# A change to a kernel

A Trainium2 kernel in raw Bass. Each change is traced through the code before it is run; then its result is given, and at the end why.

## The inputs

From the reference program:

~~~python
D_MODEL = 1024
BATCH = 1
SEQ = 512
DEPTH = 2
DEC_BATCH = 1
DEC_SEQ = 64
PAST_LEN = 512
CHUNK = 64
CONV_WIDTH = 3
D_CONV = D_MODEL
N_HEADS = 8
QK_NOPE = 128
QK_ROPE = 64
QK_DIM = QK_NOPE + QK_ROPE
V_DIM = D_MODEL // N_HEADS
Q_LORA = 384
KV_LORA = 256
D_FF = 4 * D_MODEL
ROPE_THETA = 10000.0
EPS = 1e-6
Q_BLOCK = 128
SM_SCALE = QK_DIM ** -0.5
NEG_INF = -1e30
OFF_C = D_CONV
OFF_X = 2 * D_CONV
OFF_Q = 3 * D_CONV
OFF_KV = OFF_Q + Q_LORA
OFF_PE = OFF_KV + KV_LORA
OFF_GA = OFF_PE + QK_ROPE
OFF_GB = OFF_GA + D_MODEL
D_IN = OFF_GB + D_MODEL
kernel_name = "hybrid_shortconv_mla_stream_step"
_drawn_inputs = setup_inputs
def setup_inputs(seed: int = 0) -> dict:
    key = jax.random.key(seed)
    ks = jax.random.split(key, 24)
    f32 = jnp.float32
    def nrm(k, shape, scale):
        return jax.random.normal(k, shape, f32) * scale
    def gain(k, n):
        return 1.0 + 0.05 * jax.random.normal(k, (DEPTH, n), f32)
    return {
        "x_prompt": nrm(ks[0], (BATCH, SEQ, D_MODEL), 1.0),
        "x_sample": nrm(ks[1], (DEC_BATCH, DEC_SEQ, D_MODEL), 1.0),
        "cache_ckv": nrm(ks[2], (DEPTH, DEC_BATCH, PAST_LEN, KV_LORA), 1.0),
        "cache_kpe": nrm(ks[3], (DEPTH, DEC_BATCH, PAST_LEN, QK_ROPE), 1.0),
        "state_conv": nrm(ks[4], (DEPTH, DEC_BATCH, CONV_WIDTH - 1, D_CONV), 1.0),
        "w_in": nrm(ks[5], (DEPTH, D_MODEL, D_IN), D_MODEL ** -0.5),
        "conv_w": nrm(ks[6], (DEPTH, CONV_WIDTH, D_CONV), CONV_WIDTH ** -0.5),
        "w_uq": nrm(ks[7], (DEPTH, Q_LORA, N_HEADS * QK_DIM), Q_LORA ** -0.5),
        "w_uk": nrm(ks[8], (DEPTH, KV_LORA, N_HEADS * QK_NOPE), KV_LORA ** -0.5),
        "w_uv": nrm(ks[9], (DEPTH, KV_LORA, N_HEADS * V_DIM), KV_LORA ** -0.5),
        "w_o": nrm(ks[10], (DEPTH, D_MODEL, D_MODEL), D_MODEL ** -0.5),
        "w1": nrm(ks[11], (DEPTH, D_MODEL, D_FF), D_MODEL ** -0.5),
        "w2": nrm(ks[12], (DEPTH, D_FF, D_MODEL), D_FF ** -0.5),
        "g_pre_mix": gain(ks[13], D_MODEL),
        "g_post_mix": gain(ks[14], D_MODEL),
        "g_pre_ffn": gain(ks[15], D_MODEL),
        "g_post_ffn": gain(ks[16], D_MODEL),
        "g_q": gain(ks[17], Q_LORA),
        "g_kv": gain(ks[18], KV_LORA),
    }
def setup_inputs(seed=0):
    import zlib
    import numpy as np
    out = dict(_drawn_inputs(seed))
    spreads = {}
    factors = {'g_q': 8.0}
    for name, (base, spread) in spreads.items():
        noise = np.random.default_rng([zlib.crc32(name.encode()), seed]).standard_normal(out[name].shape)
        drawn = base * np.exp(spread * noise) if base else spread * noise
        out[name] = __import__('jax').numpy.asarray(drawn.astype(out[name].dtype))
    for name, factor in factors.items():
        out[name] = (out[name] * factor).astype(out[name].dtype)
    return out
~~~

## The kernel

This version passes the check below. Parts that the changes do not touch are left out, as marked.

~~~python
from contextlib import ExitStack
import numpy as np
import concourse.bass as bass
from concourse import mybir
F32 = mybir.dt.float32
F32R = mybir.dt.float32r
ALU = mybir.AluOpType
ACT = mybir.ActivationFunctionType
AXX = mybir.AxisListType.X
AXXY = mybir.AxisListType.XY
P = 128
D = 1024
DEPTH = 2
# ... lines 14 to 17 left out
HEADS = 8
# ... lines 19 to 21 left out
DFF = 4 * D
# ... lines 23 to 28 left out
GROUPS = DFF // 512
WARM = 27
N_P1, N_HEAD, N_WO, N_GRP = 6, 5, 8, 4
NB = N_P1 + N_HEAD * HEADS + N_WO + 2 * N_GRP * GROUPS
FIRST_PAIR = 2
# ... lines 34 to 36 left out
SLOT_HD = [1, 2, 3, 0, 4]
# ... lines 38 to 45 left out
def n_w1(g, j):
    return NBC + 4 * (g - FIRST_PAIR) + j if g >= FIRST_PAIR else n_wo(8) + 4 * g + j
# ... lines 48 to 55 left out
def slots_pair(g, p):
    return EARLY if g == 2 or (g, p) == (GROUPS - 1, 1) else LATE
# ... lines 58 to 61 left out
def ffn_loads():
# ... lines 63 to 66 left out
    for g in range(3, GROUPS - 1):
        order += [("pair", g, 1, 0), ("pair", g, 1, 1)]
        if g < GROUPS - 2:
# ... lines 70 to 73 left out
        if g < GROUPS - 2:
# ... lines 75 to 78 left out
    for block in order:
        if block[0] == "pair":
            s = slots_pair(block[1], block[2])[block[3]]
        else:
            s = (slot_w1 if block[0] == "w1" else slot_w2)(block[1], block[2])
        uses[s] += 1
        use_of[block] = uses[s]
# ... lines 86 to 90 left out
    return USE_OF["w2", g, j]
def pair_landed(L, g, p, i):
# ... lines 93 to 98 stand in the diff
WO_A = [R3 + m for m in range(8)]
WO_B = [R3 + m for m in range(8, 16)]
# ... lines 101 to 112 left out
def r_pair(g, p, i):
    return R5 + 7 * pair_no(0, g, p) + i
# ... lines 115 to 123 left out
STEPS = GROUPS - 2
# ... lines 125 to 156 left out
def square_slots():
    slots, users = {}, {}
# ... lines 159 to 163 left out
        slots[value] = len(used) % n, used[-n] if len(used) >= n else None
        used.append(value)
    return slots
SQ_SLOTS = square_slots()
# ... lines 168 to 185 left out
class Plan:
    def __init__(self, nc, ctx):
# ... lines 188 to 191 left out
        def semaphore(name):
            return ctx.enter_context(nc.semaphore(name))
# ... lines 194 to 223 left out
        self.ring_full = semaphore("ring_full")
        self.ring_free = semaphore("ring_free")
        self.w2_full = semaphore("w2_full")
        self.w2_free = semaphore("w2_free")
        self.ones_made = semaphore("ones_made")
        self.sum_hi = semaphore("sum_hi")
# ... lines 230 to 301 left out
        self.f_hi = semaphore("f_hi")
        self.f_lo = semaphore("f_lo")
# ... lines 304 to 310 stand in the diff
        self.pair_lo = semaphore("pair_lo")
        self.latents_stored = semaphore("latents_stored")
# ... lines 313 to 316 left out
        self.slots = [self.slot0, self.slot1, self.slot2, self.slot3, self.slot4, self.slot5, self.slot6, self.slot7]
        self.x_landed = [self.x_landed0, self.x_landed1, self.x_landed2, self.x_landed3,
                         self.x_landed4, self.x_landed5, self.x_landed6, self.x_landed7]
    def memory(self):
# ... lines 321 to 329 left out
        def split(name, shape, raw=False):
# ... lines 331 to 333 left out
            if not raw:
# ... lines 335 to 353 left out
        p1 = mark[0]
# ... lines 355 to 414 left out
        slots = mark[0]
# ... lines 416 to 422 left out
        self.ft, self.ff = put("ft", [P, 2, NH]), put("ff", [P, 2, NH])
# ... lines 424 to 426 left out
        def at(name, offset, shape, dt=F32):
# ... lines 428 to 437 left out
        self.u1, self.u2 = at("pair_u1", sums + tile + row, [P, NH]), at("pair_u2", sums + tile + 2 * row, [P, NH])
        assert p1 + 3 * tile + 3 * row <= shared and sums + tile + 3 * row <= slots
        assert small_at + 3 * tile <= clear
    def mixed(self, t, k):
        lo, raw = (self.ml[t], self.mraw[t]) if t < 3 or k < 3 else (self.ml_end, self.mraw_end)
# ... lines 443 to 448 left out
    def half_slot(self, s, i):
        cs = slice(512 * i, 512 * (i + 1))
        hi, lo, raw = self.slot(s)
        return hi[:, cs], lo[:, cs], raw[:, cs]
    def slot(self, s):
        if s < 5:
            return self.wh[:, s, :], self.wl[:, s, :], self.wraw[:, s, :]
        return self.w8h[:, s - 5, :], self.w8l[:, s - 5, :], self.w8raw[:, s - 5, :]
# ... lines 457 to 462 left out
def full(L, idx):
    return L * RING + (idx + 1)
# ... lines 465 to 468 left out
def w2_filled(L, g, k):
    return L * W2N + (16 * w2_step(g) + k + 1)
# ... lines 471 to 499 left out
def f_ready(L, g, half):
    return f_at(L, g, half, 2 if g >= FIRST_PAIR and half == 1 else 3)
# ... lines 502 to 515 left out
class Own:
    def __init__(self, dve, sem, base):
        self.dve, self.sem, self.base, self.n = dve, sem, base, 0
    def step(self, ins):
        ins.then_inc(self.sem, 1)
        self.n += 1
    def wait(self, back=0):
# ... lines 523 to 526 left out
def program(nc, x_in, consts, tables, blocks, small, uv, cache_t, cache_n, cache_pe,
            x_out, kv_out, kpe_out, conv_out):
    with ExitStack() as ctx:
# ... lines 530 to 536 stand in the diff
def loads(nc, block, pl, x_in, consts, tables, blocks, small, uv, cache_t, cache_n, cache_pe, x_out):
    @block.sync
    def _(sp):
        def slot_load(L, n, s):
            sp.dma_start(pl.slot(s)[2], blocks[L * NB + n]).then_inc(pl.slots[s], 16)
        def x_load(i, half):
            two = slice(2 * i, 2 * i + 2)
            sp.dma_start(pl.x[:, two, cols(half)], x_in[:, two, cols(half)]).then_inc(pl.x_landed[4 * half + i], 16)
        def even_small(L, p):
            both = small[L * 5 + p]
            values = pl.sraw[:, SV:SPE].rearrange("p (c h d) -> p c h d", c=CC, h=2)
            sp.dma_start(pl.sraw[:, 0:SKT], both[:, 0:UV]).then_inc(pl.small_landed, 16)
            sp.dma_start(pl.sraw[:, SKT:SV], both[:, UKT:UPE]).then_inc(pl.small_landed, 16)
            for h in range(2):
                of_h = both[:, SWE * h + UV:SWE * h + UKT].rearrange("p (c d) -> p c d", c=CC)
                sp.dma_start(values[:, :, h, :], of_h).then_inc(pl.small_landed, 16)
            sp.dma_start(pl.sraw[:, SPE:SME], both[:, UPE:SWE]).then_inc(pl.small_landed, 16)
        def odd_small(L, p):
            of_h = small[L * 5 + p][:, SWE:SWE + SWO]
            sp.dma_start(pl.sraw[:, 0:SKT], of_h[:, 0:UV]).then_inc(pl.small_landed, 16)
            sp.dma_start(pl.sraw[:, SKT:SMO], of_h[:, UKT:UPE]).then_inc(pl.small_landed, 16)
        first = pl.slot(SLOT_P1[0])[2]
        sp.dma_start(pl.consts[:, C_EPS:], consts[:, C_EPS:]).then_inc(pl.consts_landed, 16)
        x_load(0, 0)
        sp.dma_start(first[:, 0:512], blocks[0][:, 0:512]).then_inc(pl.first_landed, 16)
        x_load(1, 0)
        sp.dma_start(first[:, 512:1024], blocks[0][:, 512:1024]).then_inc(pl.slots[SLOT_P1[0]], 16)
# ... lines 564 to 567 left out
        sp.dma_start(pl.consts[:, 0:C_EPS], consts[:, 0:C_EPS]).then_inc(pl.ones_landed, 16)
# ... lines 569 to 573 left out
        for L in range(DEPTH):
            if L > 0:
                for b, j in ((0, 0), (1, 0), (2, 1), (3, 2), (4, 2), (5, 3)):
                    sp.wait_ge(pl.w2_full, w2_block_done(L - 1, GROUPS - 1, j))
                    slot_load(L, b, SLOT_P1[b])
                sp.wait_ge(pl.s_valued, L * 4)
# ... lines 580 to 582 left out
            sp.wait_ge(pl.row_sum, 2 * L + 1)
            sp.dma_start(pl.cos[:, :], tables[0]).then_inc(pl.tables_landed, 16)
            sp.dma_start(pl.sin[:, :], tables[1]).then_inc(pl.tables_landed, 16)
            for i, b in ((2, 0), (1, 2), (4, 4)):
                sp.wait_ge(pl.ring_full, full(L, r_p1(1, b)))
                slot_load(L, n_head(0, i), SLOT_HD[i])
            for p in range(HEADS // 2):
                for e in range(2):
                    for i in range(N_HEAD):
                        if i == 2:
                            sp.wait_ge(pl.absorbed, L * HEADS + p * 2 + (e + 1))
                            if e == 0:
                                odd_small(L, p)
                            elif p < HEADS // 2 - 1:
                                even_small(L, p + 1)
                            else:
                                sp.dma_start(pl.sraw[:, 0:SMV], small[L * 5 + HEADS // 2][:, 0:SMV]) \
                                    .then_inc(pl.small_landed, 16)
                        if p * 2 + e == HEADS - 1 and i == 2:
                            sp.dma_start(pl.ctraw[:, :, 0:PAST], cache_t[L]).then_inc(pl.cache_landed, 16)
                            for rows in (slice(0, ROPE), slice(ROPE, P)):
                                sp.dma_start(pl.kcraw[rows, 0:PAST], cache_pe[L]).then_inc(pl.cache_landed, 16)
                            sp.wait_ge(pl.scored, (L + 1) * HEADS * KT)
                            sp.dma_start(pl.naraw[:, :, :], cache_n[L]).then_inc(pl.nat_landed, 16)
                        sp.wait_ge(pl.ring_full, p * 20 + full(L, r_hd(e, i, 1)))
                        sp.dma_start(pl.slot(SLOT_HD[i])[2], blocks[L * NB + p * 10 + (n_head(e + 1, i))]) \
                            .then_inc(pl.slots[SLOT_HD[i]], 16)
            sp.wait_ge(pl.merged, L * HEADS + HEADS)
            for m in range(5, 8):
                slot_load(L, n_wo(m), SLOT_WO[m])
            sp.wait_ge(pl.s_valued, L * 4 + 2)
            sp.dma_start(pl.sraw[:, 0:SMV], uv[L]).then_inc(pl.small_landed, 16)
            def after_w1(g, j):
                sp.wait_ge(pl.ring_full, full(L, r_w1(g, 1, j)))
            def after_w2(g, j):
                sp.wait_ge(pl.w2_full, w2_block_done(L, g, j))
            def after_pair(g, p, i):
                sp.wait_ge(pl.ring_full, full(L, r_pair(g, p, i)))
            def w1_load(g, j):
                slot_load(L, n_w1(g, j), slot_w1(g, j))
# ... lines 623 to 629 stand in the diff
                    w1_load(g, j)
            for g in range(2):
                for j in range(4):
                    after_w1(g, j)
# ... lines 634 to 647 stand in the diff
            w2_load(2, 1)
            after_pair(2, 1, 6)
# ... lines 650 to 673 stand in the diff
            w2_load(7, 0)
            after_pair(7, 0, 6)
            w2_load(6, 1)
            w2_load(6, 2)
            after_pair(7, 1, 4)
            w2_load(7, 1)
            w2_load(6, 3)
            after_pair(7, 1, 6)
            w2_load(7, 2)
            w2_load(7, 3)
        sp.wait_ge(pl.x_new, x_new(DEPTH - 1, "post_a", KC - 1))
        sp.dma_start(x_out[:, :, cols(0)], pl.x[:, :, cols(0)]).then_inc(pl.x_stored, 16)
        for i, (m0, m1) in enumerate(TAIL_MOVED):
# ... lines 687 to 695 stand in the diff
        pool.sem_inc(pl.pv_read, 1)
        def key_rope(L, half):
            cs, n = cols(half), 2 * L + half
            pool.wait_ge(pl.key_swapped, n + 1)
            if half == 1:
                pool.wait_ge(pl.key_roped, n)
            nc.gpsimd.tensor_tensor(pl.rope1_t[:, :], pl.kpe[:, cs], pl.cos[:, cs], ALU.mult) \
                .then_inc(pl.key_turned, 1)
            nc.gpsimd.tensor_tensor(pl.rope1_s[:, half, :], pl.rope1_s[:, half, :], pl.sin[:, cs], ALU.mult) \
                .then_inc(pl.key_turned, 1)
            pool.wait_ge(pl.key_turned, 3 * n + 2)
            nc.gpsimd.tensor_tensor(pl.rope1_t[:, :], pl.rope1_t[:, :], pl.rope1_s[:, half, :], ALU.add) \
                .then_inc(pl.key_turned, 1)
            pool.wait_ge(pl.key_turned, 3 * n + 3)
            pool.wait_ge(pl.rooted, root(L, ("rx_a", "rx_b")[half]))
            nc.gpsimd.tensor_tensor(pl.kpe[:, cs], pl.rope1_t[:, :], pl.rx[:, cs], ALU.mult) \
                .then_inc(pl.key_roped, 1)
        for L in range(DEPTH):
# ... lines 714 to 719 stand in the diff
                .then_inc(pl.tail_moved, 1)
def scalar_engine(nc, block, pl, x_in, x_out, kv_out, kpe_out, conv_out):
    act = nc.scalar
    @block.scalar
    def _(eng):
        def weight_hi(L, n, s, use):
            eng.wait_ge(pl.slots[s], (L * SLOT_USES[s] + use) * 16)
            hi, _, raw = pl.slot(s)
            act.activation(hi, raw, ACT.Copy).then_inc(pl.weights_hi, 1)
# ... lines 729 to 736 left out
        def square_of(src, value, slot, first):
            if value in SQ_SLOTS:
                _, last_user = SQ_SLOTS[value]
                if last_user:
                    eng.wait_ge(pl.summed, last_user + 2)
                act.activation(slot, src, ACT.Square).then_inc(pl.squared, 1)
# ... lines 743 to 752 left out
        def ring_root(dst, L, idx):
            eng.wait_ge(pl.ring_full, full(L, idx))
# ... lines 755 to 770 left out
        def next_norm(L, name, m, half, col, new, part=None):
# ... lines 772 to 792 left out
        hi, _, raw = pl.slot(SLOT_P1[0])
        eng.wait_ge(pl.first_landed, 16)
        act.activation(hi[:, 0:512], raw[:, 0:512], ACT.Copy).then_inc(pl.first_hi, 1)
        first_hi(2)
        first_hi(3)
        eng.wait_ge(pl.slots[SLOT_P1[0]], 16)
        act.activation(hi[:, 512:1024], raw[:, 512:1024], ACT.Copy).then_inc(pl.weights_hi, 1)
        for m in range(4, KC):
            first_hi(m)
        hi, _, raw = pl.slot(SLOT_P1[1])
# ... lines 803 to 810 left out
        for L in range(DEPTH):
# ... lines 812 to 902 left out
            for p in range(HEADS // 2):
                for e in range(2):
# ... lines 905 to 908 left out
                    def next_weight(i):
# ... lines 910 to 912 left out
                        hi, _, raw = pl.slot(s)
# ... lines 914 to 1079 left out
            def w2_hi(g, j):
                weight_hi(L, n_w2(g, j), slot_w2(g, j), use_w2(g, j))
# ... lines 1082 to 1088 left out
            def hidden_hi(g, half, j):
# ... lines 1090 to 1093 left out
                ft = pl.ft[:, j % 2, :]
                act.activation(ft, pl.ring[:, bank(L, idx), 0:NH], ACT.Relu).then_inc(pl.ring_free, 1)
                eng.wait_ge(pl.ring_free, freed(L, idx))
                act.activation(pl.fh[:, g % 2, j, cols(half)], ft, ACT.Square).then_inc(pl.f_hi, 1)
# ... lines 1098 to 1139 left out
            def mix_hi(out, src, made):
                eng.wait_ge(pl.mix_made, 21 * L + made)
# ... lines 1142 to 1145 left out
            def pair_f(g, p, i, read):
                which, half = PAIR_TILES[i]
                j, ft, ff = 2 * p + which, pl.ft[:, i % 2, :], pl.ff[:, i % 2, :]
                eng.wait_ge(pl.ring_free, freed(L, r_pair(g, p, read)))
                eng.wait_ge(pl.f_lo, f_at(L, g, half, j) - 2)
                act.activation(ft, ft, ACT.Relu).then_inc(pl.pair_relu, 1)
                eng.wait_ge(pl.pair_relu, 4 * pair_no(L, g, p) + i + 1)
                act.activation(ff, ft, ACT.Square).then_inc(pl.pair_square, 1)
                act.activation(pl.f_tile(g, j, half)[0], ft, ACT.Square).then_inc(pl.f_hi, 1)
# ... lines 1155 to 1162 left out
            def first_copy(g, p):
                eng.wait_ge(pl.ring_full, full(L, r_pair(g, p, 0)))
                eng.wait_ge(pl.ring_free, freed(L, r_pair(g, p, -1)))
                act.activation(pl.u1[:, :], pl.ring[:, bank(L, r_pair(g, p, 0)), 0:NH], ACT.Copy) \
                    .then_inc(pl.ring_free, 1)
            def block_hi(g, p):
                s = slots_pair(g, p)[0]
                eng.wait_ge(pl.slots[s], pair_landed(L, g, p, 0))
                act.activation(pl.slot(s)[0], pl.slot(s)[2], ACT.Copy).then_inc(pl.pair_hi, 1)
            def half_hi(g, p):
                s = slots_pair(g, p)[1]
# ... lines 1174 to 1188 stand in the diff
            normed_hi(4, 0, 17)
            mix_hi(pl.mh[1][:, :, :], pl.mraw[1][:, :, :], 18)
            mix_hi(pl.mh[2][:, :, :], pl.mraw[2][:, :, :], 19)
            mix_hi(pl.mh[3][:, 0:3, :], pl.mraw[3][:, :, :], 20)
# ... lines 1193 to 1199 stand in the diff
            pair_c21(2, 0)
# ... lines 1201 to 1218 stand in the diff
            w2_hi(2, 1)
            w2_hi(2, 2)
            block_hi(3, 1)
            pair_c21(3, 0)
            pair_c22(3, 0)
            pair_c12(3, 0)
# ... lines 1225 to 1231 stand in the diff
                    block_hi(g, 1)
                    pair_c21(g, 0)
# ... lines 1234 to 1242 stand in the diff
                    w2_hi(g, 1)
                block_hi(g + 1, 0)
                pair_c21(g, 1)
# ... lines 1246 to 1264 stand in the diff
            w2_hi(6, 1)
            w2_hi(6, 2)
# ... lines 1267 to 1269 left out
            w2_hi(7, 1)
            w2_hi(6, 3)
            w2_hi(7, 2)
            w2_hi(7, 3)
            def post_square(half, m):
                eng.wait_ge(pl.w2_free, w2_freed(L, GROUPS - 1, 8 * half + m))
# ... lines 1276 to 1320 left out
    at = SUM_AT[name]
# ... lines 1322 to 1324 left out
    at = (0, 128, 512, 1024)[t]
# ... lines 1326 to 1333 left out
    at = 512 * (t % 2)
# ... lines 1335 to 1338 left out
    at = 512 * (half + (1 - e))
    return pl.att[:, at:at + NH]
def value_tiles(pl, two):
    at = (1536, 0)[two]
# ... lines 1343 to 1345 left out
def vector_engine(nc, block, pl):
    dve = nc.vector
    @block.vector
    def _(eng):
        def minus(out, a, hi):
            return dve.tensor_tensor(out, a, hi.bitcast(F32), ALU.subtract)
        def weight_lo(L, n, s):
            eng.wait_ge(pl.weights_hi, L * NBC + (n + 1))
            hi, lo, raw = pl.slot(s)
# ... lines 1355 to 1363 left out
        def residual(own, half, post, pre, value, between=None):
# ... lines 1365 to 1377 left out
        def add(value, ss, sq):
# ... lines 1379 to 1407 left out
        def first_part(b, k, sem):
            hi, lo, raw = pl.slot(SLOT_P1[b])
# ... lines 1410 to 1429 left out
        own = Own(eng, pl.dve_own, 0)
        for L in range(DEPTH):
# ... lines 1432 to 1559 left out
            for p in range(HEADS // 2):
                for e in range(2):
# ... lines 1562 to 1571 left out
                    def next_weight(i):
                        n = n_head(e, 4) if i == 0 else n_head(e + 1, i - 1)
                        eng.wait_ge(pl.weights_hi, L * NBC + p * 10 + (n + 1))
                        hi, lo, raw = pl.slot(SLOT_HD[4 if i == 0 else i - 1])
# ... lines 1576 to 1847 left out
            def hidden01(g, half, j):
                ft, ff = pl.ft[:, j % 2, :], pl.ff[:, j % 2, :]
                eng.wait_ge(pl.ring_free, freed(L, r_w1(g, half, j)))
                dve.tensor_tensor(ff, ft, ft, ALU.mult).then_inc(pl.f_made, 1)
# ... lines 1852 to 1854 left out
            def ff_factor(half, name):
                dst = pl.rx2[:, cols(half)]
                eng.wait_ge(pl.sum_full, sum_at(L, name))
                dve.tensor_scalar(dst, sum_tile(pl, name), 1.0 / D, EPS, ALU.mult, ALU.add).then_inc(pl.ff_read, 1)
# ... lines 1859 to 1862 left out
            def w2_out(g, k):
                m, half = w2_place(g, k)
                eng.wait_ge(pl.w2_full, w2_filled(L, g, k))
                src, dst = pl.att[:, 512 * (k % 4):512 * (k % 4) + NH], pl.my[:, m, cols(half)]
                if g == 0:
                    dve.tensor_tensor(dst, src, pl.rx2[:, cols(half)], ALU.mult).then_inc(pl.w2_free, 1)
                else:
                    dve.tensor_tensor(dst, src, dst, ALU.add).then_inc(pl.w2_free, 1)
# ... lines 1871 to 1912 left out
            def normed_x(k0, half):
                cs = cols(half)
                eng.wait_ge(pl.rooted, root(L, ("ff_a", "ff_b")[half]))
                for k in range(k0, k0 + 4):
                    dve.scalar_tensor_tensor(out=pl.xlraw[:, k, cs], in0=pl.x[:, k, cs], scalar=pl.gain(L, G_FF + k),
                                             in1=pl.rx[:, cs], op0=ALU.mult, op1=ALU.mult).then_inc(pl.mix_made, 1)
            def x_raw(k0, half, n=4):
                return pl.xlraw[:, k0:k0 + n, cols(half)]
            def difference(out, a, b, made):
                eng.wait_ge(pl.mix_made, 21 * L + made)
                dve.tensor_tensor(out, a, b, ALU.subtract).then_inc(pl.mix_made, 1)
            def mix_lo(out, raw, high, made, hi):
                eng.wait_ge(pl.mix_made, 21 * L + made)
                eng.wait_ge(pl.mix_hi, 8 * L + hi)
                minus(out, raw, high).then_inc(pl.mix_lo, 1)
# ... lines 1928 to 1969 stand in the diff
                eng.wait_ge(pl.ring_full, full(L, r_pair(g, p, i)))
            def ring_read(g, p, i):
                eng.wait_ge(pl.ring_free, freed(L, r_pair(g, p, i)))
            def f_done(g, p, i):
                which, half = PAIR_TILES[i]
                j = 2 * p + which
                eng.wait_ge(pl.pair_square, 4 * pair_no(L, g, p) + i + 1)
# ... lines 1977 to 1979 left out
            def pair_c11(g, p):
                ring_ready(g, p, 1)
                ring_read(g, p, 0)
# ... lines 1983 to 1989 stand in the diff
                dve.tensor_tensor(pl.u2[:, :], pl.u1[:, :], ring_of(g, p, 3), ALU.add).then_inc(pl.ring_free, 1)
# ... lines 1991 to 2002 stand in the diff
                dve.tensor_tensor(pl.ft[:, 1, :], pl.u1[:, :], ring_of(g, p, 6), ALU.add).then_inc(pl.ring_free, 1)
            def pair_out(g, p, w2_g, w2_j):
                if w2_g < GROUPS - 2:
# ... lines 2006 to 2010 left out
                if w2_g < GROUPS - 2:
                    w2_lo(w2_g, w2_j + 1)
                pair_c21(g, p)
                pair_c22(g, p)
# ... lines 2015 to 2035 stand in the diff
            w2_out(0, 1)
            difference(pl.mraw[0][:, :, :], x_raw(0, 1), x_raw(0, 0), 8)
            normed_x(4, 1)
            w2_out(0, 2)
            normed_x(4, 0)
            w2_out(0, 3)
            difference(pl.mraw[1][:, :, :], x_raw(4, 1), pl.mraw[0][:, :, :], 13)
            w2_out(0, 4)
            difference(pl.mraw[2][:, :, :], x_raw(4, 1), x_raw(0, 1), 13)
            normed_lo(0, 0, 9, 1)
            w2_out(0, 5)
            difference(pl.mraw[3][:, :, :], x_raw(4, 0, 3), pl.mraw[1][:, 0:3, :], 18)
            difference(pl.mraw_end[:, :, :], x_raw(7, 0, 1), pl.mraw[1][:, 3:4, :], 18)
            w2_out(0, 6)
# ... lines 2050 to 2066 stand in the diff
            mix_lo(pl.ml_end[:, :, :], pl.mraw_end[:, :, :], pl.mh[3][:, 3:4, :], 21, 8)
            pair_c11(2, 0)
# ... lines 2069 to 2071 left out
            pair_u2(2, 0)
            pair_c21(2, 0)
# ... lines 2074 to 2107 stand in the diff
            w2_lo(2, 0)
            pair_u1(3, 0)
# ... lines 2110 to 2121 left out
            for g in range(4, GROUPS - 1):
                pair_out(g, 0, g - 1, 2)
# ... lines 2124 to 2145 stand in the diff
            w2_lo(7, 0)
            pair_u1(7, 1)
# ... lines 2148 to 2158 left out
            def last_out(half, m):
                w2_out(GROUPS - 1, 8 * half + m)
# ... lines 2161 to 2207 left out
def tensor_engine(nc, block, pl):
# ... lines 2209 to 2223 left out
    def _(eng):
# ... lines 2225 to 2250 left out
        for _ in range(WARM):
            pe.matmul(pl.ring[:, 3, 0:NH], pl.clear[:, 0:P], pl.clear[:, P:P + NH], start=True, stop=True)
        for L in range(DEPTH):
            def block_half(at, idx, s, half, weight=None, x_ready=None, k0=0, k1=KC):
# ... lines 2255 to 2258 left out
                hi, lo, _ = pl.slot(s)
# ... lines 2260 to 2267 left out
            def blocks_together(half, todo, x_ready, after=None):
                def part(idx, s, k0, k1):
                    hi, lo, _ = pl.slot(s)
# ... lines 2271 to 2497 left out
            def w1(g, half, j, ready=None):
                weight = lo_made(L, n_w1(g, j)) if half == 0 else None
                block_half(0, r_w1(g, half, j), slot_w1(g, j), half, weight, ready)
            def w2_part(out, g, m, half, first, last):
# ... lines 2502 to 2505 left out
                hi, lo, _ = pl.slot(slot_w2(g, m // 2))
# ... lines 2507 to 2514 left out
            def w2_blocks(g, two):
                for k in range(8 * two, 8 * two + 8):
# ... lines 2517 to 2525 stand in the diff
                    return lambda k: pl.mixed(t, k)[0:2]
                def product(i, weight, x_of):
                    eng.wait_ge(pl.ring_free, may_fill(L, r_pair(g, p, i)))
                    out = pl.ring[:, bank(L, r_pair(g, p, i)), 0:NH]
                    hi, lo, _ = weight
                    for k in range(4):
                        w = slice(k * P, (k + 1) * P)
# ... lines 2533 to 2551 stand in the diff
                out = w2_bank(g, k)
                w2_part(out, g, m, half, True, False)
                w2_part(out, g + 1, m, half, False, True).then_inc(pl.w2_full, 1)
# ... lines 2555 to 2611 left out
def kernel(x_prompt, x_sample, cache_ckv, cache_kpe, state_conv, w_in, conv_w, w_uq, w_uk, w_uv, w_o, w1, w2,
# ... lines 2613 to 2625 left out
    for L in range(DEPTH):
        at = C_GAIN + L * NG
# ... lines 2628 to 2639 left out
    blocks = np.zeros((DEPTH * NB + 1, P, 1024), np.float32)
    def block(n, w):
        blocks[n] = per_feature(w).reshape(P, 1024)
# ... lines 2643 to 2647 left out
    for L in range(DEPTH):
# ... lines 2649 to 2665 left out
    for L in range(DEPTH):
# ... lines 2667 to 2702 left out
~~~

## The check

Each version is built for the chip and then run in the instruction-level simulator with its race detector on. The run must end, and the outputs must be finite and agree with the reference within bounds. A version can fail by a data race, a semaphore race, a deadlock, NaN or inf, wrong values, a read of memory that it has not written, or a refusal by the build. The simulator fills memory that was never written with NaN and refuses most reads of bytes that still belong to an earlier tile.

## Change 1, to the kernel above

~~~diff
--- before.py
+++ after.py
@@ -93,6 +93,8 @@
     return 16 * (L * SLOT_USES[slots_pair(g, p)[i]] + USE_OF["pair", g, p, i])
 def pair_no(L, g, p):
     return L * PAIRS + 2 * (g - FIRST_PAIR) + p
+def based(L, g, p):
+    return 16 * (pair_no(L, g, p) + 1)
 P1_ORDER = [(half, b) for half in range(2) for b in range(6)]
 HD0 = len(P1_ORDER)
 R3 = HD0 + 10 * HEADS
@@ -304,7 +306,13 @@
         self.mix_made = semaphore("mix_made")
         self.mix_hi = semaphore("mix_hi")
         self.mix_lo = semaphore("mix_lo")
-        self.pair_sum = semaphore("pair_sum")
+        self.left_based = semaphore("left_based")
+        self.left_first = semaphore("left_first")
+        self.sum1_based = semaphore("sum1_based")
+        self.sum4_based = semaphore("sum4_based")
+        self.sum1_made = semaphore("sum1_made")
+        self.sum2_made = semaphore("sum2_made")
+        self.sum4_made = semaphore("sum4_made")
         self.pair_relu = semaphore("pair_relu")
         self.pair_square = semaphore("pair_square")
         self.pair_hi = semaphore("pair_hi")
@@ -530,7 +538,7 @@
         pl = Plan(nc, ctx)
         block = ctx.enter_context(nc.Block())
         loads(nc, block, pl, x_in, consts, tables, blocks, small, uv, cache_t, cache_n, cache_pe, x_out)
-        key_rotation(nc, block, pl)
+        rotation_and_sums(nc, block, pl, blocks)
         scalar_engine(nc, block, pl, x_in, x_out, kv_out, kpe_out, conv_out)
         vector_engine(nc, block, pl)
         tensor_engine(nc, block, pl)
@@ -623,7 +631,40 @@
             def w2_load(g, j):
                 slot_load(L, n_w2(g, j), slot_w2(g, j))
             def pair_load(g, p, i):
-                slot_load(L, n_w1(g, 2 * p + i), slots_pair(g, p)[i])
+                s = slots_pair(g, p)[i]
+                if i == 0:
+                    slot_load(L, n_w1(g, 2 * p), s)
+                else:
+                    sp.dma_start(pl.half_slot(s, 1)[2], quarter(g, 2 * p + 1, 1)).then_inc(pl.slots[s], 16)
+            def quarter(g, j, k):
+                return blocks[L * NB + n_w1(g, j)][:, 512 * k:512 * (k + 1)]
+            def left_base(g, p):
+                left = pl.slot(slots_pair(g, p)[2])[2].rearrange("p (b k) -> p b k", b=2)
+                if pair_no(L, g, p) > 0:
+                    sp.wait_ge(pl.left_first, 16 * pair_no(L, g, p))
+                a11 = quarter(g, 2 * p, 0).unsqueeze(1).broadcast_to([P, 2, 512])
+                sp.dma_start(left, a11).then_inc(pl.left_based, 16)
+            def sum1_base(g, p):
+                if pair_no(L, g, p) > 0:
+                    sp.wait_ge(pl.sum1_made, 16 * pair_no(L, g, p))
+                sp.dma_start(pl.half_slot(slots_pair(g, p)[3], 0)[2], quarter(g, 2 * p + 1, 0)) \
+                    .then_inc(pl.sum1_based, 16)
+            def sum4_base(g, p):
+                if pair_no(L, g, p) > 0:
+                    sp.wait_ge(pl.sum4_made, 16 * pair_no(L, g, p))
+                sp.dma_start(pl.half_slot(slots_pair(g, p)[3], 1)[2], quarter(g, 2 * p, 1)) \
+                    .then_inc(pl.sum4_based, 16)
+            def next_couple(g, p, g1, p1):
+                after_pair(g, p, 1)
+                pair_load(g1, p1, 0)
+                after_pair(g, p, 3)
+                left_base(g1, p1)
+                after_pair(g, p, 4)
+                pair_load(g1, p1, 1)
+                after_pair(g, p, 5)
+                sum1_base(g1, p1)
+                after_pair(g, p, 6)
+                sum4_base(g1, p1)
             for g in range(2):
                 for j in range(4):
                     sp.wait_ge(pl.ring_full, full(L, WO_B[4 * g + j]))
@@ -634,14 +675,18 @@
                     w2_load(g, j)
             after_w2(0, 0)
             pair_load(2, 0, 0)
+            left_base(2, 0)
             after_w2(0, 1)
             pair_load(2, 0, 1)
-            after_pair(2, 0, 1)
-            pair_load(2, 1, 0)
-            after_pair(2, 0, 4)
-            pair_load(2, 1, 1)
+            sum1_base(2, 0)
+            sum4_base(2, 0)
+            next_couple(2, 0, 2, 1)
             pair_load(3, 0, 0)
             pair_load(3, 0, 1)
+            after_w2(0, 3)
+            left_base(3, 0)
+            sum1_base(3, 0)
+            sum4_base(3, 0)
             after_pair(2, 1, 1)
             w2_load(2, 0)
             after_pair(2, 1, 4)
@@ -650,24 +695,25 @@
             w2_load(2, 2)
             w2_load(2, 3)
             for g in range(3, GROUPS - 1):
-                after_pair(g, 0, 1)
-                pair_load(g, 1, 0)
-                after_pair(g, 0, 4)
-                pair_load(g, 1, 1)
+                next_couple(g, 0, g, 1)
                 for j in range(2):
                     after_w2(g - 1, j)
                     if g < GROUPS - 2:
                         w2_load(g, j)
                     else:
                         pair_load(g + 1, 1, j)
-                after_pair(g, 1, 1)
-                pair_load(g + 1, 0, 0)
-                after_pair(g, 1, 4)
-                pair_load(g + 1, 0, 1)
+                next_couple(g, 1, g + 1, 0)
+                after_w2(g - 1, 2)
                 if g < GROUPS - 2:
-                    for j in range(2, 4):
-                        after_w2(g - 1, j)
-                        w2_load(g, j)
+                    w2_load(g, 2)
+                else:
+                    left_base(g + 1, 1)
+                after_w2(g - 1, 3)
+                if g < GROUPS - 2:
+                    w2_load(g, 3)
+                else:
+                    sum1_base(g + 1, 1)
+                    sum4_base(g + 1, 1)
             after_pair(7, 0, 1)
             w2_load(6, 0)
             after_pair(7, 0, 4)
@@ -687,9 +733,24 @@
             sp.wait_ge(pl.tail_moved, i + 1)
             sp.dma_start(x_out[:, m0:m1, cols(1)], pl.x[:, m0:m1, cols(1)]).then_inc(pl.x_stored, 16)
         sp.wait_ge(pl.x_stored, 16 * (1 + len(TAIL_MOVED) + len(TAIL_ADDED)))
-def key_rotation(nc, block, pl):
+def rotation_and_sums(nc, block, pl, blocks):
     @block.gpsimd
     def _(pool):
+        def weight_sums(L, g, p):
+            s, at = slots_pair(g, p), based(L, g, p)
+            a21, a22 = (blocks[L * NB + n_w1(g, 2 * p + 1)][:, 512 * k:512 * (k + 1)] for k in range(2))
+            left, sum2 = pl.slot(s[2])[2], pl.half_slot(s[2], 0)[2]
+            sum1, sum4 = (pl.half_slot(s[3], k)[2] for k in range(2))
+            pool.wait_ge(pl.left_based, at)
+            pool.dma_start(left.rearrange("p (b k) -> p b k", b=2), a21.unsqueeze(1).broadcast_to([P, 2, 512]),
+                           accum_op=ALU.add).then_inc(pl.left_first, 16)
+            pool.wait_ge(pl.sum1_based, at)
+            pool.dma_start(sum1, a22, accum_op=ALU.add).then_inc(pl.sum1_made, 16)
+            pool.wait_ge(pl.left_first, at)
+            pool.dma_start(sum2, a22, accum_op=ALU.add).then_inc(pl.sum2_made, 16)
+            pool.wait_ge(pl.sum2_made, at)
+            pool.wait_ge(pl.sum4_based, at)
+            pool.dma_start(sum4, sum2, accum_op=ALU.add).then_inc(pl.sum4_made, 16)
         pool.sem_inc(pl.ring_free, 4)
         pool.sem_inc(pl.w2_free, 4)
         pool.sem_inc(pl.summed, 2)
@@ -714,6 +775,9 @@
             pool.wait_ge(pl.tables_landed, L * 32 + 32)
             key_rope(L, 0)
             key_rope(L, 1)
+            for g in range(FIRST_PAIR, GROUPS):
+                for p in range(2):
+                    weight_sums(L, g, p)
         for i, (m0, m1) in enumerate(TAIL_MOVED):
             pool.wait_ge(pl.tail_factored, i + 1)
             nc.gpsimd.tensor_tensor(pl.x[:, m0:m1, cols(1)], pl.x[:, m0:m1, cols(1)], pl.last[:, m0:m1, :], ALU.add) \
@@ -1174,15 +1238,15 @@
                 hi, _, raw = pl.half_slot(s, 1)
                 eng.wait_ge(pl.slots[s], pair_landed(L, g, p, 1))
                 act.activation(hi, raw, ACT.Copy).then_inc(pl.pair_hi, 1)
-            def sum_hi(g, p, made, i, k):
-                hi, _, raw = pl.half_slot(slots_pair(g, p)[i], k)
-                eng.wait_ge(pl.pair_sum, 4 * pair_no(L, g, p) + made)
+            def left_hi(g, p):
+                hi, _, raw = pl.slot(slots_pair(g, p)[2])
+                eng.wait_ge(pl.sum2_made, based(L, g, p))
                 act.activation(hi, raw, ACT.Copy).then_inc(pl.pair_hi, 1)
-            def sums_hi(g, p):
-                sum_hi(g, p, 1, 2, 0)
-                sum_hi(g, p, 2, 3, 0)
-                sum_hi(g, p, 3, 2, 1)
-                sum_hi(g, p, 4, 3, 1)
+            def right_hi(g, p):
+                hi, _, raw = pl.slot(slots_pair(g, p)[3])
+                eng.wait_ge(pl.sum1_made, based(L, g, p))
+                eng.wait_ge(pl.sum4_made, based(L, g, p))
+                act.activation(hi, raw, ACT.Copy).then_inc(pl.pair_hi, 1)
             normed_hi(0, 0, 4)
             mix_hi(pl.mh[0][:, :, :], pl.mraw[0][:, :, :], 9)
             normed_hi(4, 1, 13)
@@ -1193,7 +1257,8 @@
             mix_hi(pl.mh[3][:, 3:4, :], pl.mraw_end[:, :, :], 21)
             block_hi(2, 0)
             half_hi(2, 0)
-            sums_hi(2, 0)
+            left_hi(2, 0)
+            right_hi(2, 0)
             first_copy(2, 0)
             pair_c11(2, 0)
             block_hi(2, 1)
@@ -1201,18 +1266,17 @@
             pair_c22(2, 0)
             pair_c12(2, 0)
             half_hi(2, 1)
-            sums_hi(2, 1)
             block_hi(3, 0)
             half_hi(3, 0)
-            sum_hi(3, 0, 1, 2, 0)
+            left_hi(2, 1)
+            right_hi(2, 1)
             first_copy(2, 1)
-            sum_hi(3, 0, 2, 3, 0)
-            sum_hi(3, 0, 3, 2, 1)
-            sum_hi(3, 0, 4, 3, 1)
             pair_c11(2, 1)
             pair_c21(2, 1)
+            left_hi(3, 0)
             pair_c22(2, 1)
             pair_c12(2, 1)
+            right_hi(3, 0)
             first_copy(3, 0)
             w2_hi(2, 0)
             pair_c11(3, 0)
@@ -1225,7 +1289,6 @@
             w2_hi(2, 3)
             for g in range(3, GROUPS - 1):
                 if g > 3:
-                    w2_hi(g - 1, 2)
                     first_copy(g, 0)
                     pair_c11(g, 0)
                     w2_hi(g - 1, 3)
@@ -1234,9 +1297,10 @@
                     pair_c22(g, 0)
                     pair_c12(g, 0)
                 half_hi(g, 1)
-                sums_hi(g, 1)
                 if g < GROUPS - 2:
                     w2_hi(g, 0)
+                left_hi(g, 1)
+                right_hi(g, 1)
                 first_copy(g, 1)
                 pair_c11(g, 1)
                 if g < GROUPS - 2:
@@ -1246,19 +1310,20 @@
                 pair_c22(g, 1)
                 pair_c12(g, 1)
                 half_hi(g + 1, 0)
-                sums_hi(g + 1, 0)
+                if g < GROUPS - 2:
+                    w2_hi(g, 2)
+                left_hi(g + 1, 0)
+                right_hi(g + 1, 0)
             block_hi(7, 1)
             half_hi(7, 1)
-            sum_hi(7, 1, 1, 2, 0)
             first_copy(7, 0)
-            sum_hi(7, 1, 2, 3, 0)
-            sum_hi(7, 1, 3, 2, 1)
-            sum_hi(7, 1, 4, 3, 1)
             pair_c11(7, 0)
             w2_hi(6, 0)
             pair_c21(7, 0)
+            left_hi(7, 1)
             pair_c22(7, 0)
             pair_c12(7, 0)
+            right_hi(7, 1)
             first_copy(7, 1)
             w2_hi(7, 0)
             pair_c11(7, 1)
@@ -1928,42 +1993,18 @@
             def normed_lo(k0, half, made, hi):
                 at = (slice(0, P), slice(k0, k0 + 4), cols(half))
                 mix_lo(pl.xl[at], pl.xlraw[at], pl.xh[at], made, hi)
-            def pair_sums(g, p):
-                n, s = 4 * pair_no(L, g, p), slots_pair(g, p)
-                a11, a12, a21, a22 = (pl.half_slot(s[i], k)[2] for i in range(2) for k in range(2))
-                s1, s2, s3, s4 = (pl.half_slot(s[i], k)[2] for i in range(2, 4) for k in range(2))
-                eng.wait_ge(pl.slots[s[0]], pair_landed(L, g, p, 0))
-                eng.wait_ge(pl.slots[s[1]], pair_landed(L, g, p, 1))
-                if (g, p) == (2, 0):
-                    eng.wait_ge(pl.w2_full, w2_filled(L, 0, 7))
-                elif (g, p) == (3, 0):
-                    eng.wait_ge(pl.w2_full, w2_filled(L, 0, 15))
-                elif (g, p) == (GROUPS - 1, 1):
-                    eng.wait_ge(pl.w2_full, w2_filled(L, GROUPS - 3, 15))
-                else:
-                    eng.wait_ge(pl.ring_full, full(L, r_pair(g, p, -1)))
-                dve.tensor_tensor(s1, a21, a22, ALU.add).then_inc(pl.pair_sum, 1)
-                dve.tensor_tensor(s3, a11, a21, ALU.subtract).then_inc(pl.pair_sum, 1)
-                eng.wait_ge(pl.pair_sum, n + 1)
-                dve.tensor_tensor(s2, s1, a11, ALU.subtract).then_inc(pl.pair_sum, 1)
-                eng.wait_ge(pl.pair_sum, n + 3)
-                dve.tensor_tensor(s4, a12, s2, ALU.subtract).then_inc(pl.pair_sum, 1)
-            def pair_lo(g, p, views, hi, made):
-                eng.wait_ge(pl.pair_hi, 6 * pair_no(L, g, p) + hi)
-                eng.wait_ge(pl.pair_sum, 4 * pair_no(L, g, p) + made)
+            def pair_lo(g, p, views, hi):
+                eng.wait_ge(pl.pair_hi, 4 * pair_no(L, g, p) + hi)
                 minus(views[1], views[2], views[0]).then_inc(pl.pair_lo, 1)
-            def lo_a22(g, p):
-                pair_lo(g, p, pl.half_slot(slots_pair(g, p)[1], 1), 2, 1)
-            def lo_s3(g, p):
-                pair_lo(g, p, pl.half_slot(slots_pair(g, p)[3], 0), 4, 2)
-            def lo_a11(g, p):
-                pair_lo(g, p, pl.half_slot(slots_pair(g, p)[0], 0), 1, 3)
-            def lo_s12(g, p):
-                pair_lo(g, p, pl.slot(slots_pair(g, p)[2]), 5, 4)
-            def lo_a12(g, p):
-                pair_lo(g, p, pl.half_slot(slots_pair(g, p)[0], 1), 1, 4)
-            def lo_s4(g, p):
-                pair_lo(g, p, pl.half_slot(slots_pair(g, p)[3], 1), 6, 4)
+            def block_lo(g, p):
+                pair_lo(g, p, pl.slot(slots_pair(g, p)[0]), 1)
+            def half_lo(g, p):
+                pair_lo(g, p, pl.half_slot(slots_pair(g, p)[1], 1), 2)
+            def left_lo(g, p):
+                eng.wait_ge(pl.sum4_made, based(L, g, p))
+                pair_lo(g, p, pl.slot(slots_pair(g, p)[2]), 3)
+            def right_lo(g, p):
+                pair_lo(g, p, pl.slot(slots_pair(g, p)[3]), 4)
             def ring_of(g, p, i):
                 return pl.ring[:, bank(L, r_pair(g, p, i)), 0:NH]
             def ring_ready(g, p, i):
@@ -1983,7 +2024,7 @@
                 dve.tensor_tensor(pl.ft[:, 0, :], pl.u1[:, :], ring_of(g, p, 1), ALU.add).then_inc(pl.ring_free, 1)
             def pair_u1(g, p):
                 ring_ready(g, p, 2)
-                dve.tensor_tensor(pl.u1[:, :], pl.u1[:, :], ring_of(g, p, 2), ALU.add).then_inc(pl.ring_free, 1)
+                dve.tensor_tensor(pl.u1[:, :], pl.u1[:, :], ring_of(g, p, 2), ALU.subtract).then_inc(pl.ring_free, 1)
             def pair_u2(g, p):
                 ring_ready(g, p, 3)
                 ring_read(g, p, 2)
@@ -1991,12 +2032,12 @@
             def pair_c21(g, p):
                 ring_ready(g, p, 4)
                 ring_read(g, p, 3)
-                dve.tensor_tensor(pl.ft[:, 1, :], pl.u2[:, :], ring_of(g, p, 4), ALU.add).then_inc(pl.ring_free, 1)
+                dve.tensor_tensor(pl.ft[:, 1, :], ring_of(g, p, 4), pl.u2[:, :], ALU.subtract).then_inc(pl.ring_free, 1)
             def pair_c22(g, p):
                 ring_ready(g, p, 5)
-                own.step(dve.tensor_tensor(pl.ft[:, 0, :], pl.u2[:, :], ring_of(g, p, 5), ALU.add))
+                own.step(dve.tensor_tensor(pl.ft[:, 0, :], ring_of(g, p, 5), pl.u2[:, :], ALU.subtract))
                 own.wait()
-                dve.tensor_tensor(pl.u1[:, :], pl.u1[:, :], ring_of(g, p, 5), ALU.add).then_inc(pl.ring_free, 1)
+                dve.tensor_tensor(pl.u1[:, :], pl.u1[:, :], ring_of(g, p, 5), ALU.subtract).then_inc(pl.ring_free, 1)
             def pair_c12(g, p):
                 ring_ready(g, p, 6)
                 ring_read(g, p, 5)
@@ -2015,21 +2056,17 @@
                 f_done(g, p, 1)
                 pair_c12(g, p)
             def outs_and_lo(g, k0, g0, p0, g1, p1):
-                pair_sums(g1, p1)
                 f_done(g0, p0, 2)
                 w2_out(g, k0)
                 f_done(g0, p0, 3)
                 w2_out(g, k0 + 1)
-                lo_a22(g1, p1)
-                lo_s3(g1, p1)
+                block_lo(g1, p1)
                 w2_out(g, k0 + 2)
-                lo_a11(g1, p1)
-                lo_s12(g1, p1)
-                w2_out(g, k0 + 3)
-                lo_a12(g1, p1)
-                lo_s4(g1, p1)
-                for k in range(k0 + 4, k0 + 8):
+                half_lo(g1, p1)
+                for k in range(k0 + 3, k0 + 8):
                     w2_out(g, k)
+                left_lo(g1, p1)
+                right_lo(g1, p1)
             w2_out(0, 0)
             normed_x(0, 0)
             normed_x(0, 1)
@@ -2050,17 +2087,14 @@
             normed_lo(4, 0, 21, 4)
             w2_out(0, 7)
             mix_lo(pl.ml[1][:, :, :], pl.mraw[1][:, :, :], pl.mh[1][:, :, :], 21, 5)
-            pair_sums(2, 0)
             w2_out(0, 8)
             mix_lo(pl.ml[2][:, :, :], pl.mraw[2][:, :, :], pl.mh[2][:, :, :], 19, 6)
-            lo_a22(2, 0)
+            block_lo(2, 0)
             w2_out(0, 9)
-            lo_s3(2, 0)
-            lo_a11(2, 0)
-            lo_s12(2, 0)
+            half_lo(2, 0)
+            left_lo(2, 0)
             w2_out(0, 10)
-            lo_a12(2, 0)
-            lo_s4(2, 0)
+            right_lo(2, 0)
             mix_lo(pl.ml[0][:, :, :], pl.mraw[0][:, :, :], pl.mh[0][:, :, :], 18, 2)
             w2_out(0, 11)
             mix_lo(pl.ml[3][:, :, :], pl.mraw[3][:, :, :], pl.mh[3][:, 0:3, :], 20, 7)
@@ -2074,34 +2108,28 @@
             pair_c22(2, 0)
             f_done(2, 0, 1)
             pair_c12(2, 0)
-            pair_sums(2, 1)
             f_done(2, 0, 2)
             w2_out(0, 12)
             f_done(2, 0, 3)
-            lo_a22(2, 1)
-            lo_s3(2, 1)
+            block_lo(2, 1)
             w2_out(0, 13)
-            lo_a11(2, 1)
-            lo_s12(2, 1)
-            lo_a12(2, 1)
+            half_lo(2, 1)
             w2_out(0, 14)
-            lo_s4(2, 1)
             w2_out(0, 15)
-            pair_sums(3, 0)
-            lo_a22(3, 0)
+            left_lo(2, 1)
+            right_lo(2, 1)
             pair_c11(2, 1)
-            lo_s3(3, 0)
-            lo_a11(3, 0)
+            block_lo(3, 0)
             pair_u1(2, 1)
-            lo_s12(3, 0)
-            lo_a12(3, 0)
+            half_lo(3, 0)
             pair_u2(2, 1)
-            lo_s4(3, 0)
             f_done(2, 1, 0)
             pair_c21(2, 1)
             pair_c22(2, 1)
             f_done(2, 1, 1)
             pair_c12(2, 1)
+            left_lo(3, 0)
+            right_lo(3, 0)
             f_done(2, 1, 2)
             f_done(2, 1, 3)
             pair_c11(3, 0)
@@ -2124,22 +2152,19 @@
                 outs_and_lo(g - 1, 0, g, 0, g, 1)
                 pair_out(g, 1, g, 0)
                 outs_and_lo(g - 1, 8, g, 1, g + 1, 0)
-            pair_sums(7, 1)
-            lo_a22(7, 1)
+            block_lo(7, 1)
             pair_c11(7, 0)
-            lo_s3(7, 1)
-            lo_a11(7, 1)
+            half_lo(7, 1)
             pair_u1(7, 0)
-            lo_s12(7, 1)
-            lo_a12(7, 1)
             pair_u2(7, 0)
-            lo_s4(7, 1)
             f_done(7, 0, 0)
             pair_c21(7, 0)
             pair_c22(7, 0)
             f_done(7, 0, 1)
             w2_lo(6, 0)
             pair_c12(7, 0)
+            left_lo(7, 1)
+            right_lo(7, 1)
             f_done(7, 0, 2)
             f_done(7, 0, 3)
             pair_c11(7, 1)
@@ -2517,9 +2542,9 @@
                     m, half = w2_place(g, k)
                     w2_part(w2_bank(g, k), g, m, half, True, True).then_inc(pl.w2_full, 1)
             def pair(g, p):
-                s, n = slots_pair(g, p), 6 * pair_no(L, g, p)
+                s, n = slots_pair(g, p), 4 * pair_no(L, g, p)
                 a11, a12, _, a22 = (pl.half_slot(s[i], k) for i in range(2) for k in range(2))
-                s1, s2, s3, s4 = (pl.half_slot(s[i], k) for i in range(2, 4) for k in range(2))
+                s2, s3, s1, s4 = (pl.half_slot(s[i], k) for i in range(2, 4) for k in range(2))
                 def x_at(k0, half):
                     return lambda k: rows_of(xs, ALL, k0 + k, cols(half))
                 def mixed(t):
@@ -2533,19 +2558,19 @@
                         ins = mm3(pe, out, (hi[:, w], lo[:, w]), x_of(k), k == 0, k == 3)
                     ins.then_inc(pl.ring_full, 1)
                 eng.wait_ge(pl.mix_lo, 8 * L + 2)
-                eng.wait_ge(pl.pair_lo, n + 3)
+                eng.wait_ge(pl.pair_lo, n + 1)
                 product(0, a11, x_at(0, 0))
-                eng.wait_ge(pl.pair_lo, n + 5)
                 product(1, a12, x_at(4, 0))
                 eng.wait_ge(pl.mix_lo, 8 * L + 3)
+                eng.wait_ge(pl.pair_lo, n + 3)
                 product(2, s2, mixed(1))
                 eng.wait_ge(pl.mix_lo, 8 * L + 4)
                 product(3, s3, mixed(2))
                 eng.wait_ge(pl.mix_lo, 8 * L + 7)
                 product(4, a22, mixed(3))
+                eng.wait_ge(pl.pair_lo, n + 4)
                 product(5, s1, mixed(0))
                 eng.wait_ge(pl.mix_lo, 8 * L + 8)
-                eng.wait_ge(pl.pair_lo, n + 6)
                 product(6, s4, x_at(4, 1))
             def w2_two(g, k):
                 m, half = w2_place(g, k)
~~~

### Trace

1. Hunks in diff order.
 - `based(L,g,p)` = 16*(pair_no+1), a threshold for DMA semaphores.
 - Semaphores: `pair_sum` goes; `left_based`, `left_first`, `sum1_based`, `sum4_based`, `sum1_made`, `sum2_made`, `sum4_made` arrive.
 - `program`: `rotation_and_sums` replaces `key_rotation` and takes `blocks`.
 - SP: `pair_load(...,1)` fetches only the a22 half; `left_base`, `sum1_base`, `sum4_base` and `next_couple` fill the raw parts of slots s[2] and s[3]; load order changes.
 - Pool: `weight_sums` issues four accumulating DMAs per pair.
 - ScalarE: `left_hi` and `right_hi` replace four `sum_hi`, so `pair_hi` rises by 4 per pair instead of 6; calls are reordered and `w2_hi(g, 2)` moves.
 - VectorE: `pair_sums` goes; `block_lo`, `half_lo`, `left_lo`, `right_lo` wait on 4*pair_no+hi; signs change in `pair_u1`, `pair_c21`, `pair_c22`; calls are reordered.
 - TensorE: operands become `s2, s3, s1, s4`, with `pair_lo` thresholds n+1, n+3, n+4 and n = 4*pair_no.

2. Do add-only sums still give the product? Left starts as a11 in both halves and gains a21 in both; half 0 gains a22. So s3 = a11+a21 and s2 = a11+a21+a22; s1 = a21+a22 and s4 = a12+s2. The printed mixes are T1 = x(0,1)-x(0,0), T2 = x(4,1)-T1, T3 = x(4,1)-x(0,1), and product 4 takes x(4,0)-T2. This is the seven-product scheme with a21 and a22 negated: s2·T2 is subtracted in `pair_u1`, C21 = ring4-u2, C22 = ring5-u2, and C12 = u1-ring5+ring6. The new signs agree, and each product's operand matches the slot half holding it.

3. Are the new operands legal? The accumulating DMAs are issued from Pool, and the Trainium skill's DMA page ties accumulation to that software path. The zero step is on the source; each destination names every element once. In `pair_c21` only `ring_of` lies in PSUM. No illegal operand appears.

4. Are accumulates on the same bytes ordered? The same page warns that an accumulate beside another write can lose data. `left_first` follows `wait_ge(left_based, at)`; sum2 follows `wait_ge(left_first, at)`; sum4 follows `sum2_made` and `sum4_based`. For pair 0 these are 16, for pair 11 of layer 0 they are 192. Each base waits for the preceding pair's accumulate, so two DMAs never fill one threshold together. The chain is ordered.

5. May a base overwrite bytes still in use? `left_base(2,1)` comes after `after_pair(2,0,3)`: product 3 follows `pair_lo` n+3, which follows `left_lo(2,0)`, which waited on `sum4_made`. Thus the DMA read of sum2 and the reads of raw are over. `sum1_base` and `sum4_base` come after products 5 and 6, past `right_lo`. `left_base(2,0)` now comes after `after_w2(0, 0)` alone, where the removed DVE code waited for `w2_filled(L, 0, 7)`. The slot lists are left out, so whether that suffices is not decided here. For (3,0) the base waits `after_w2(0, 3)`. For (7,1) it waits `after_w2(5, 2)`, then `after_w2(5, 3)` for s[3], in place of `w2_filled(L, 5, 15)`.

6. Does `w2_hi(g, 2)` change the order of `weights_hi`? It moves from the start of trip g+1 to the end of trip g. It remains after `w2_hi(g,1)` and before `w2_hi(g,3)`, and the calls crossed count `pair_hi`. For g=3..5 each is still made once. Its load waits on `after_w2(g-1, 2)`; the DVE clears w2_out(g-1, 8..15) before `left_lo(g+1,0)`, so no cycle appears.

7. Does `pair_hi` count in the order that 4*pair_no+hi assumes? Layer 0, ScalarE order, first pair: block_hi(2,0)=1, half_hi=2, left_hi=3, right_hi=4. Pair (2,0) has number 0 and its thresholds 1 to 4 match.

8. Next trip, pair (2,1), number 1, needing 5, 6, 7, 8. The issued order is `block_hi(2, 1)`=5, `half_hi(2, 1)`=6, then `block_hi(3, 0)`=7, `half_hi(3, 0)`=8, then `left_hi(2, 1)`=9, `right_hi(2, 1)`=10, later `left_hi(3, 0)`=11 and `right_hi(3, 0)`=12. The removed code ran `sums_hi(2, 1)` before `block_hi(3, 0)`, keeping pairs contiguous; the new order does not.

9. On VectorE, `left_lo(2,1)` waits `sum4_made` >= 32, then `pair_hi` >= 4+3 = 7. Value 7 is reached by `block_hi(3,0)`, not `left_hi(2,1)`. It then runs `minus(views[1], views[2], views[0])`, reading the whole hi of s[2], which `left_hi(2,1)` writes. `right_lo(2,1)` waits for 8, given by `half_hi(3,0)`, while `right_hi(2,1)` gives 10.

10. Does anything else order them? `sum4_made` comes from Pool, whose chain needs `sum2_made`, a DMA, not ScalarE. The printed DVE calls just before are `w2_out(0, 14)`, `w2_out(0, 15)` and `half_lo(2, 1)` (threshold 6); none needs `left_hi(2,1)`. In the opposite direction, ScalarE goes on to `first_copy(2, 1)` only afterwards. `right_hi(2,1)` itself starts only at `sum4_made`, the same event that releases `left_lo`, so `right_lo` can read s[3] hi while it is being written. TensorE then takes `pair_lo` n+3 = 7 and n+4 = 8 as readiness, and those do not cover the hi write either.

11. Other pairs: (3,0), number 2, needs 9 to 12. `block_lo(3,0)` waits 9, later than its own 7, so it is merely late; left and right match 11 and 12. In the loop, `right_hi(g, 1)` precedes `block_hi(g + 1, 0)`; at the end `right_hi(g + 1, 0)` for (7,0) precedes `block_hi(7, 1)`. Those stay contiguous. Totals per layer are 12 pairs × 4 = 48, so layer 1 repeats the fault at (2,1).

12. Could it be a semaphore race instead? All `pair_hi` increments come from ScalarE in its FIFO order, so each value has one fixed producer; the wait is deterministic but names the wrong instruction. Nothing stalls, since every count is reached. Among what stays unordered are the hi write against the DVE read, and for s[2] TensorE's read after it. The forecast is a data race on hi of the s[2] and s[3] slots of pair (2,1) in layer 0, with possible stale values second.

Verdict before the run: it fails with a data race (chance of passing: 4 in 100).

### Result

The version failed with a data race.

~~~text
RaceCondition: Single-core race (core 0)
READ(w_hi_65) without proper synchronization with prior op WRITE(w_hi_65) which is Activation instruction #508, but this READ is only synchronized with Activation instructions through #506.
Prior Instruction I-2174 : ACT Activation wait:S[sum2_made]>=32 out=[dt.float32r@w_hi_65_set+4096:[[5120, 128], [1, 1024]]] in=[dt.float32@w_raw_67_set+4096:[[5120, 128], [1, 1024]], 0, 1, 0] func=ActivationFunctionType.Copy  update:S[pair_hi]++1
Current Instruction I-5805 : DVE TensorTensor wait:S[pair_hi]>=7 out=[dt.float32r@w_lo_66_set+4096:[[5120, 128], [1, 1024]]] in=[dt.float32@w_raw_67_set+4096:[[5120, 128], [1, 1024]], dt.float32@w_hi_65_set+4096:[[5120, 128], [1, 1024]]] op=AluOpType.subtract  update:S[pair_lo]++1
~~~

## Trying a fix

Steps 8 and 9 found it: DVE I-5805, `left_lo(2,1)`, waits `pair_hi` >= 7. Activation #506, `block_hi(3, 0)`, gives 7; `left_hi(2, 1)`, I-2174 and #508, gives 9. The repair makes ScalarE count pairs contiguously; no other printed place breaks that order.

~~~diff
--- before.py
+++ after.py
@@ -1267,8 +1267,8 @@
             pair_c12(2, 0)
             half_hi(2, 1)
+            left_hi(2, 1)
+            right_hi(2, 1)
             block_hi(3, 0)
             half_hi(3, 0)
-            left_hi(2, 1)
-            right_hi(2, 1)
             first_copy(2, 1)
             pair_c11(2, 1)
~~~

Pair (2,1) now takes `pair_hi` 5 to 8 and (3,0) takes 9 to 12, as every `pair_lo` threshold assumes, in both layers. ScalarE now meets the sums of (2,1) first; they need nothing from `block_hi(3, 0)`, so no cycle appears. The remaining risk is a fault hidden so far, chiefly the base DMAs into EARLY and LATE slots, whose lists are left out; a pass is expected. Chance of passing: 82 in 100.

The patched version passed the check.

In the simulator, the run confirms that contiguous counting cures the race; no chip ran the patched version. Nothing of the change's DMA sums is undone. The patch gives up only the early place of the first two hi copies of (3,0): ScalarE now makes them after the four of (2,1). The forecast's "in both layers" holds for the order only: the values 5 to 12 are layer 0's, and layer 1 adds 48.

## Why change 1 failed

The rule that decides the case is the counting in the code. A threshold `4 * pair_no(L, g, p) + hi` names the intended copy only while ScalarE makes the four hi copies of one pair, in the order block, half, left, right, before the next pair's. Before the change, `sums_hi(2, 1)` stood ahead of `block_hi(3, 0)` and kept all counts of (2,1) before those of (3,0).

A chip would be exposed too: the Trainium skill's architecture page calls unsynced concurrent access to one memory by independent engines a real hazard. How often the values go wrong there is not run.

The trace in hindsight. The forecast was right, by the real cause. Steps 8 and 9 decided it, and they hold: the threshold is 7 for `left_lo(2,1)` against a true count of 9, and 8 against 10 for `right_lo(2,1)`.

The message names only the left read. The right one is the same miscount, not separately run, and the repair removes it too. Step 5 left open whether `left_base(2,0)` may follow `after_w2(0, 0)` alone, because the slot lists are left out; the patched version keeps those lines and passes, which settles that doubt in the simulator. The same pass supports the sign algebra of step 2 and the missing cycle of step 6.

To carry over. Where a wait is a per-group base plus an index on a counter that one engine raises, list that engine's increments in issue order after any reordering and check that the instruction the waiter means stands at or before the count that it waits for. A count beyond that instruction, such as the 9 that `block_lo(3,0)` waited for in the failing order, is only late, provided that the longer wait closes no cycle.
